# Weight hi/lo splitting for the FFN and second-block units: the low part is made on the Scalar engine and an accumulating Pool-queue DMA instead of on the Vector engine

A Trainium2 kernel in raw Bass, reviewed for correctness before it was run.

## The reference

~~~python
import math
import jax, jax.numpy as jnp
from jax import lax
import numpy as np
D_MODEL = 1024
BATCH = 1
SEQ = 512
DEPTH = 1
CHUNK = 64
N_META = 16
N_HEADS = 8
HEAD_DIM = 64
V_HEAD_DIM = 2 * HEAD_DIM
ATT_QK = N_HEADS * 2 * HEAD_DIM
ATT_V = N_HEADS * V_HEAD_DIM
CONV_CH = D_MODEL
CONV_K = 31
D_FF = 2816
FFN_CONV_K = 3
QB = 128
NEG_INF = -1e30
IN_COLS = 2 * ATT_QK + ATT_V + 2 * CONV_CH + 2 * D_MODEL
def _rms(x, w, eps=1e-6):
    xf = x.astype(jnp.float32)
    y = xf * lax.rsqrt(jnp.mean(xf * xf, axis=-1, keepdims=True) + eps)
    return (y * w.astype(jnp.float32)).astype(x.dtype)
def _layernorm(x, w, b, eps=1e-5):
    xf = x.astype(jnp.float32)
    mu = jnp.mean(xf, axis=-1, keepdims=True)
    xc = xf - mu
    y = xc * lax.rsqrt(jnp.mean(xc * xc, axis=-1, keepdims=True) + eps)
    return (y * w.astype(jnp.float32) + b.astype(jnp.float32)).astype(x.dtype)
def _causal_dwconv(x, w, b):
    k, c = w.shape
    y = lax.conv_general_dilated(
        x, w[:, None, :].astype(x.dtype), window_strides=(1,), padding=[(k - 1, 0)],
        dimension_numbers=('NWC', 'WIO', 'NWC'), feature_group_count=c)
    return y + b.astype(x.dtype)
def _diff_attention(q, k, v, lam, cid):
    b, lp = q.shape[0], q.shape[1]
    nblk = lp // QB
    qf = q.astype(jnp.float32) * (HEAD_DIM ** -0.5)
    kf = k.astype(jnp.float32)
    vf = v.astype(jnp.float32)
    def block(i):
        start = i * QB
        qb = lax.dynamic_slice_in_dim(qf, start, QB, axis=1)
        qc = lax.dynamic_slice_in_dim(cid, start, QB, axis=0)
        s = jnp.einsum('bqhmd,bkhmd->bhmqk', qb, kf)
        mask = cid[None, :] <= qc[:, None]
        p = jax.nn.softmax(jnp.where(mask, s, NEG_INF), axis=-1)
        a = p[:, :, 0] - lam * p[:, :, 1]
        return jnp.einsum('bhqk,bkhe->bqhe', a, vf)
    o = lax.map(block, jnp.arange(nblk))
    return jnp.moveaxis(o, 0, 1).reshape(b, lp, N_HEADS, V_HEAD_DIM)
def first_inputs(seed: int = 0) -> dict:
    key = jax.random.key(seed)
    ks = jax.random.split(key, 24)
    f32 = jnp.float32
    nrm = lambda k, shape, scale: (jax.random.normal(k, shape, f32) * scale)
    gain = lambda k, shape: 1.0 + 0.05 * jax.random.normal(k, shape, f32)
    L = DEPTH
    return {
        "x": nrm(ks[0], (BATCH, SEQ, D_MODEL), 1.0),
        "meta_tokens": nrm(ks[1], (N_META, D_MODEL), 0.5),
        "norm_mix_w": gain(ks[2], (L, D_MODEL)),
        "w_in": nrm(ks[3], (L, D_MODEL, IN_COLS), D_MODEL ** -0.5),
        "lambda_q1": nrm(ks[4], (L, HEAD_DIM), 0.1),
        "lambda_k1": nrm(ks[5], (L, HEAD_DIM), 0.1),
        "lambda_q2": nrm(ks[6], (L, HEAD_DIM), 0.1),
        "lambda_k2": nrm(ks[7], (L, HEAD_DIM), 0.1),
        "subln_w": gain(ks[8], (L, V_HEAD_DIM)),
        "conv_dw_w": nrm(ks[9], (L, CONV_K, CONV_CH), CONV_K ** -0.5),
        "conv_dw_b": nrm(ks[10], (L, CONV_CH), 0.02),
        "conv_ln_w": gain(ks[11], (L, CONV_CH)),
        "conv_ln_b": nrm(ks[12], (L, CONV_CH), 0.02),
        "w_conv_out": nrm(ks[13], (L, CONV_CH, D_MODEL), CONV_CH ** -0.5),
        "w_out": nrm(ks[14], (L, D_MODEL, D_MODEL), D_MODEL ** -0.5),
        "norm_ffn_w": gain(ks[15], (L, D_MODEL)),
        "w_up": nrm(ks[16], (L, D_MODEL, 2 * D_FF), D_MODEL ** -0.5),
        "ffn_dw_w": nrm(ks[17], (L, FFN_CONV_K, 2 * D_FF), FFN_CONV_K ** -0.5),
        "ffn_dw_b": nrm(ks[18], (L, 2 * D_FF), 0.02),
        "w_down": nrm(ks[19], (L, D_FF, D_MODEL), D_FF ** -0.5),
        "norm_final_w": gain(ks[20], (D_MODEL,)),
    }
def first_block(x, meta_tokens, norm_mix_w, w_in, lambda_q1, lambda_k1, lambda_q2, lambda_k2,
              subln_w, conv_dw_w, conv_dw_b, conv_ln_w, conv_ln_b, w_conv_out, w_out,
              norm_ffn_w, w_up, ffn_dw_w, ffn_dw_b, w_down, norm_final_w):
    b, s, d = x.shape
    total = s + N_META
    lp = ((total + QB - 1) // QB) * QB
    meta = jnp.broadcast_to(meta_tokens[None].astype(x.dtype), (b, N_META, d))
    h = jnp.concatenate([meta, x], axis=1)
    h = jnp.pad(h, ((0, 0), (0, lp - total), (0, 0)))
    pos = jnp.arange(lp)
    cid = jnp.where(pos < N_META, 0, (pos - N_META) // CHUNK + 1)
    splits = [ATT_QK, 2 * ATT_QK, 2 * ATT_QK + ATT_V,
              2 * ATT_QK + ATT_V + 2 * CONV_CH, 2 * ATT_QK + ATT_V + 2 * CONV_CH + D_MODEL]
    for l in range(DEPTH):
        lambda_init = 0.8 - 0.6 * math.exp(-0.3 * l)
        n = _rms(h, norm_mix_w[l])
        z = n @ w_in[l]
        q, k, v, glu, g_att, g_conv = jnp.split(z, splits, axis=-1)
        lam = (jnp.exp(jnp.sum(lambda_q1[l].astype(jnp.float32) * lambda_k1[l].astype(jnp.float32)))
               - jnp.exp(jnp.sum(lambda_q2[l].astype(jnp.float32) * lambda_k2[l].astype(jnp.float32)))
               + lambda_init)
        q = q.reshape(b, lp, N_HEADS, 2, HEAD_DIM)
        k = k.reshape(b, lp, N_HEADS, 2, HEAD_DIM)
        v = v.reshape(b, lp, N_HEADS, V_HEAD_DIM)
        o = _diff_attention(q, k, v, lam, cid)
        y_att = (_rms(o, subln_w[l]) * (1.0 - lambda_init)).reshape(b, lp, ATT_V).astype(h.dtype)
        u = glu[..., :CONV_CH] * jax.nn.sigmoid(glu[..., CONV_CH:])
        u = _causal_dwconv(u, conv_dw_w[l], conv_dw_b[l])
        u = jax.nn.silu(_layernorm(u, conv_ln_w[l], conv_ln_b[l]))
        y_conv = u @ w_conv_out[l]
        m = jax.nn.sigmoid(g_att) * y_att + jax.nn.sigmoid(g_conv) * y_conv
        h = h + m @ w_out[l]
        n2 = _rms(h, norm_ffn_w[l])
        up = _causal_dwconv(n2 @ w_up[l], ffn_dw_w[l], ffn_dw_b[l])
        gate, val = jnp.split(up, 2, axis=-1)
        h = h + (jax.nn.silu(gate) * val) @ w_down[l]
    out = _rms(h, norm_final_w)
    return out[:, N_META:N_META + s]
DEPTH_2 = 2
EXPAND = 2
D_MIX = EXPAND * D_MODEL
D_CONV = D_MIX // 2
D_RET = D_MIX - D_CONV
CONV_GROUPS = 8
CONV_K_2 = 3
RET_HEADS = 8
RET_HEAD_DIM = D_RET // RET_HEADS
CHUNK_2 = 128
ROPE_BASE = 10000.0
NORM_EPS = 1e-6
IN_COLS_2 = 4 * D_CONV + 4 * D_RET
def rms_norm(x, g, eps=NORM_EPS):
    xf = x.astype(jnp.float32)
    y = xf * lax.rsqrt(jnp.mean(xf * xf, axis=-1, keepdims=True) + eps)
    return (y * g.astype(jnp.float32)).astype(x.dtype)
def rotary_tables(positions):
    half = RET_HEAD_DIM // 2
    inv_freq = 1.0 / (ROPE_BASE ** (jnp.arange(half, dtype=jnp.float32) / half))
    ang = positions.astype(jnp.float32)[..., None] * inv_freq
    return jnp.cos(ang)[:, :, None, :], jnp.sin(ang)[:, :, None, :]
def apply_rotary(x, cos, sin):
    xf = x.astype(jnp.float32)
    x1, x2 = jnp.split(xf, 2, axis=-1)
    return jnp.concatenate([x1 * cos - x2 * sin, x2 * cos + x1 * sin], axis=-1).astype(x.dtype)
def causal_depthwise_conv(u, w):
    c = u.shape[-1]
    return lax.conv_general_dilated(
        u, w.astype(u.dtype)[:, None, :], window_strides=(1,), padding=[(CONV_K_2 - 1, 0)],
        dimension_numbers=("NWC", "WIO", "NWC"), feature_group_count=c)
def retention_chunkwise(q, k, v, log_gamma):
    b, s, h, dh = q.shape
    n = s // CHUNK_2
    q = q.reshape(b, n, CHUNK_2, h, dh)
    k = k.reshape(b, n, CHUNK_2, h, dh) * (dh ** -0.5)
    v = v.reshape(b, n, CHUNK_2, h, dh)
    idx = jnp.arange(CHUNK_2, dtype=jnp.float32)
    diff = idx[:, None] - idx[None, :]
    causal = diff >= 0
    decay = jnp.where(causal[None], jnp.exp(log_gamma[:, None, None] * jnp.where(causal, diff, 0.0)[None]), 0.0)
    scores = jnp.einsum("bnihd,bnjhd->bnhij", q, k).astype(jnp.float32) * decay
    intra = jnp.einsum("bnhij,bnjhe->bnihe", scores, v.astype(jnp.float32))
    k_w = jnp.exp((CHUNK_2 - 1 - idx)[:, None] * log_gamma[None, :])
    kv = jnp.einsum("bnjhd,bnjhe->nbhde", k.astype(jnp.float32) * k_w[:, :, None],
                    v.astype(jnp.float32))
    chunk_decay = jnp.exp(CHUNK_2 * log_gamma)[None, :, None, None]
    def step(state, kv_n):
        return chunk_decay * state + kv_n, state
    init = jnp.zeros((b, h, dh, dh), jnp.float32)
    _, prev = lax.scan(step, init, kv)
    q_w = jnp.exp((idx + 1.0)[:, None] * log_gamma[None, :])
    cross = jnp.einsum("bnihd,nbhde->bnihe", q.astype(jnp.float32) * q_w[:, :, None], prev)
    return (intra + cross).reshape(b, s, h, dh)
def second_inputs(seed: int = 0) -> dict:
    key = jax.random.key(seed)
    kx, kp, kn1, kw1, kc, kw2, kn2 = jax.random.split(key, 7)
    x = jax.random.normal(kx, (BATCH, SEQ, D_MODEL), jnp.float32)
    offsets = jax.random.randint(kp, (BATCH, 1), 0, 1024, dtype=jnp.int32)
    positions = offsets + jnp.arange(SEQ, dtype=jnp.int32)[None, :]
    pre_norm = 1.0 + 0.05 * jax.random.normal(kn1, (DEPTH_2, D_MODEL), jnp.float32)
    w_in = jax.random.normal(kw1, (DEPTH_2, D_MODEL, IN_COLS_2), jnp.float32) * D_MODEL ** -0.5
    conv_w = jax.random.normal(kc, (DEPTH_2, CONV_K_2, D_CONV), jnp.float32) * CONV_K_2 ** -0.5
    w_out = jax.random.normal(kw2, (DEPTH_2, D_MIX, D_MODEL), jnp.float32) * D_MIX ** -0.5
    post_norm = 1.0 + 0.05 * jax.random.normal(kn2, (DEPTH_2, D_MODEL), jnp.float32)
    return {"x": x, "positions": positions, "pre_norm": pre_norm, "w_in": w_in,
            "conv_w": conv_w, "w_out": w_out, "post_norm": post_norm}
def second_block(x, positions, pre_norm, w_in, conv_w, w_out, post_norm):
    b, s, _ = x.shape
    cos, sin = rotary_tables(positions)
    log_gamma = jnp.log1p(-jnp.exp2(-5.0 - jnp.arange(RET_HEADS, dtype=jnp.float32)))
    cuts = [D_CONV, 2 * D_CONV, 3 * D_CONV, 4 * D_CONV,
            4 * D_CONV + D_RET, 4 * D_CONV + 2 * D_RET, 4 * D_CONV + 3 * D_RET]
    for layer in range(DEPTH_2):
        h = rms_norm(x, pre_norm[layer])
        proj = jnp.einsum("bsd,dp->bsp", h, w_in[layer])
        c_b, c_c, c_x, c_z, r_q, r_k, r_v, r_z = jnp.split(proj, cuts, axis=-1)
        y_conv = c_b * causal_depthwise_conv(c_c * c_x, conv_w[layer])
        y_conv = y_conv * jax.nn.silu(c_z)
        q = apply_rotary(r_q.reshape(b, s, RET_HEADS, RET_HEAD_DIM), cos, sin)
        k = apply_rotary(r_k.reshape(b, s, RET_HEADS, RET_HEAD_DIM), cos, sin)
        v = r_v.reshape(b, s, RET_HEADS, RET_HEAD_DIM)
        ret = retention_chunkwise(q, k, v, log_gamma)
        ret = ret * lax.rsqrt(jnp.mean(ret * ret, axis=-1, keepdims=True) + NORM_EPS)
        y_ret = ret.reshape(b, s, D_RET).astype(h.dtype) * jax.nn.silu(r_z)
        mix = jnp.concatenate([y_conv.astype(h.dtype), y_ret], axis=-1)
        out = jnp.einsum("bse,ed->bsd", mix, w_out[layer])
        x = x + rms_norm(out, post_norm[layer]).astype(x.dtype)
    return x
def setup_inputs(seed=0):
    out = dict(first_inputs(seed))
    for name, value in second_inputs(seed + 1).items():
        if name != "x":
            out[name + "_2"] = value
    return out
def reference(
    x, meta_tokens, norm_mix_w, w_in, lambda_q1, lambda_k1, lambda_q2, lambda_k2, subln_w,
    conv_dw_w, conv_dw_b, conv_ln_w, conv_ln_b, w_conv_out, w_out, norm_ffn_w, w_up, ffn_dw_w,
    ffn_dw_b, w_down, norm_final_w, positions_2, pre_norm_2, w_in_2, conv_w_2, w_out_2,
    post_norm_2,
):
    x = first_block(
        x, meta_tokens, norm_mix_w, w_in, lambda_q1, lambda_k1, lambda_q2, lambda_k2, subln_w,
        conv_dw_w, conv_dw_b, conv_ln_w, conv_ln_b, w_conv_out, w_out, norm_ffn_w, w_up,
        ffn_dw_w, ffn_dw_b, w_down, norm_final_w,
    )
    return second_block(
        x, positions_2, pre_norm_2, w_in_2, conv_w_2, w_out_2, post_norm_2,
    )
_drawn_inputs = setup_inputs
def setup_inputs(seed=0):
    import zlib
    import numpy as np
    out = dict(_drawn_inputs(seed))
    spreads = {}
    factors = {'conv_ln_b': 3.718}
    for name, (base, spread) in spreads.items():
        noise = np.random.default_rng([zlib.crc32(name.encode()), seed]).standard_normal(out[name].shape)
        drawn = base * np.exp(spread * noise) if base else spread * noise
        out[name] = __import__('jax').numpy.asarray(drawn.astype(out[name].dtype))
    for name, factor in factors.items():
        out[name] = (out[name] * factor).astype(out[name].dtype)
    return out
~~~

## The kernel before

This version passed the check below.

Parts that the change does not touch are left out, as marked.

~~~python
import concourse.bass as bass
from concourse import mybir
from contextlib import ExitStack
class Count:
    def __init__(self, sem):
        self.sem, self.n = sem, 0
    def up(self, by):
        self.n += by
        return (self, self.n)
def flat(tokens):
    for t in tokens:
        if isinstance(t, list):
            yield from flat(t)
        elif t is not None:
            yield t
class Line:
    def __init__(self, sem):
        self.count, self.ops = Count(sem), []
    def put(self, after, emit, mark=True):
        token = self.count.up(1) if mark else None
        self.ops.append((list(flat(after)), emit, self.count.sem, 1 if mark else 0))
        return token
    def dma(self, after, dst, src, count):
        token = count.up(16)
        self.ops.append((list(flat(after)), lambda e: e.dma_start(dst, src), count.sem, 16))
        return token
    def play(self, eng):
        reached = {}
        for after, emit, sem, by in self.ops:
            for count, value in after:
                if reached.get(id(count), 0) < value:
                    eng.wait_ge(count.sem, value)
                    reached[id(count)] = value
            instruction = emit(eng)
            if by:
                instruction.then_inc(sem, by)
def kernel_body(
    nc, x, meta_tokens, norm_mix_w, w_in, lambda_q1, lambda_k1, lambda_q2, lambda_k2, subln_w,
    conv_dw_w, conv_dw_b, conv_ln_w, conv_ln_b, w_conv_out, w_out, norm_ffn_w, w_up, ffn_dw_w,
    ffn_dw_b, w_down, norm_final_w, positions_2, pre_norm_2, w_in_2, conv_w_2, w_out_2,
    post_norm_2, decay, shape_consts, out,
):
    F = mybir.dt.float32
    R = mybir.dt.float32r
    I32 = mybir.dt.int32
    ALU = mybir.AluOpType
    ACT = mybir.ActivationFunctionType
    AX = mybir.AxisListType
    D = 1024
    KT = 8
    NM = 16
    T1 = 528
    TQ = 514
    Q0 = 14
    T2 = 512
    NH = 8
    FF = 2816
    NFF = 22
    EPS = 1e-6
    LN_EPS = 1e-5
    LAM_INIT = 0.2
    ctx = ExitStack()
    with ctx:
        BASE = 16512
        LIMIT = 212856
        def at(name, shape, dt, off):
            n = 4
            for s in shape[1:]:
                n *= s
            assert off % 32 == 0 and off + n <= LIMIT, (name, off, n)
# ... lines 71 to 85 left out
        RAW = [at(f"raw{i}", [128, 2048], F, o_raw + 8192 * i) for i in range(3)]
        WHI = [at(f"whi{i}", [128, 1024], R, o_whi + 4096 * i) for i in range(3)]
        WLO = [at(f"wlo{i}", [128, 1024], R, o_wlo + 4096 * i) for i in range(3)]
# ... lines 89 to 119 left out
        H = at("h", [128, KT, T1], F, o_h)
        NHI = at("nhi", [128, KT, T1], R, o_nhi)
        NLO = at("nlo", [128, KT, T1], R, o_nlo)
        NF = at("nf", [128, KT, T1], F, o_nlo)
        C = at("c", [128, KT, TQ], F, o_c)
        CLO = at("clo", [128, KT, TQ], R, o_c)
        U = at("u", [128, KT, 558], F, o_u)
        M = at("m", [128, KT, TQ], F, o_u)
        MLO = at("mlo", [128, KT, TQ], R, o_u)
        K = at("k", [128, NH, T1], F, o_k)
        MHI = at("mhi", [128, KT, T1], R, o_k)
        V = at("v", [128, 5, D], F, o_v)
        Q = at("q", [128, NH, TQ], F, o_q)
        GA = at("ga", [128, NH, TQ], F, o_ga)
        XT = at("xt", [128, 4, D], F, o_k)
        XM = at("xm", [128, D], F, o_k + 16384)
        JUNK = [at(f"junk{i}", [128, D], F, o_q + 4096 * i) for i in range(2)]
        RV = at("rv", [128, D], F, o_ga)
        FA = at("fa", [128, 128], F, o_ga + 4096)
        FB = at("fb", [128, 128], F, o_ga + 4608)
        LAM = at("lam", [128, 4, 64], F, o_ga + 5120)
        FM = at("fm", [128, 128], F, o_v + 16384)
        DG = at("dg", [128, 5, 128], F, o_ga + 6144)
        SG = [at(f"sg{i}", [128, T1], F, o_q + 12224 + 2112 * i) for i in range(2)]
        VT = [at(f"vt{i}", [128, T1], F, o_q + 12224 + 2112 * i) for i in range(2)]
        LNS = at("lns", [128, TQ], F, o_ga + 10304)
        SQ = [at(f"sq{i}", [128, TQ], F, o_ga + 10304 + 2080 * (1 + i)) for i in range(2)]
        LNR = rbc[:, 0:TQ]
        P0 = [at(f"p0_{i}", [128, T1], F, o_nlo + 2112 * i) for i in range(3)]
        P1 = [at(f"p1_{i}", [128, T1], F, o_nlo + 2112 * (3 + i)) for i in range(2)]
        AT = [at(f"at{i}", [128, 5, 128], F, o_nlo + 2112 * 5 + 2560 * i) for i in range(2)]
        OS = [at(f"os{i}", [128, 128], F, o_end + 512 * i if i < 2 else o_nlo + 15680 + 512 * (i - 2)) for i in range(4)]
        OS += [rbc[:, 128 * i:128 * i + 128] for i in range(4)]
        ps_h = ctx.enter_context(nc.psum_tensor("ps", [128, 4096], F))
        P = ps_h[:, :]
        def sem(name):
            return ctx.enter_context(nc.semaphore(name))
        pe, dv, ac, po, sp = Line(sem("pe")), Line(sem("dve")), Line(sem("act")), Line(sem("pool")), Line(sem("sp"))
        def mm(after, o, w, m, start, stop_, mark=False):
            return pe.put(after, lambda e: e.matmul(o, w, m, start=start, stop=stop_), mark)
        def tr(after, o, i, mark=False):
            n = i.shape[0]
            idn = ident[0:n, 0:n]
            return pe.put(after, lambda e: e.transpose(o, i, idn), mark)
        def act(after, o, i, func, **kw):
            return ac.put(after, lambda e: e.activation(o, i, func, **kw))
        def tt(after, o, a, b, op):
            return dv.put(after, lambda e: e.tensor_tensor(o, a, b, op))
# ... lines 168 to 184 left out
                yield
                t = tt([t], a, a, v, ALU.mult)
                yield
                t = stt([t], o, a, 1.5, o, ALU.add, ALU.mult)
            return t
        def rsqrt(after, o, v, a):
            steps = rsqrt_steps(after, o, v, a)
            while True:
                try:
                    next(steps)
                except StopIteration as end:
                    return end.value
        def rsqrt_act(after, o, v, a):
            return newton([act(after, a, v, ACT.Sqrt)], o, v, a)
        def newton(after, o, v, a):
            t = recip(after, o, a)
            t = stt([t], a, o, -0.5, o, ALU.mult, ALU.mult)
            t = tt([t], a, a, v, ALU.mult)
            return stt([t], o, a, 1.5, o, ALU.add, ALU.mult)
        free = [[] for _ in range(8)]
        def claim(*banks):
            return [free[b] for b in banks]
        def release(token, *banks):
            for b in banks:
                free[b] = [token] if not isinstance(token, list) else token
        win = w_in[0]
        plan = []
        def unit(src, slots):
            plan.append((src, slots))
        def cols(w, c0, r0=0, nk=KT, n=256):
            return w[128 * r0:128 * (r0 + nk), c0:c0 + n].rearrange("(k p) c -> p k c", p=128)
        BY_COL = [(0, KT, 0, 128), (0, KT, 128, 256)]
        BY_K = [(0, 4, 0, 256), (4, 8, 0, 256)]
        for j in range(4):
            unit(cols(win, 4096 + 256 * j), BY_K if j == 0 else BY_COL)
            unit(cols(win, 3072 + 256 * j), BY_K if j == 0 else BY_COL)
        for c0 in (1024, 2048, 0):
            for j in range(4):
                unit(cols(win, c0 + 256 * j), BY_COL)
        for c0 in (5120, 5376, 6144, 6400, 6656, 6912, 5632, 5888):
            unit(cols(win, c0), BY_COL)
        for j in range(4):
            unit(cols(w_conv_out[0], 256 * j), BY_COL)
        for j in range(4):
            unit(cols(w_out[0], 256 * j), BY_K)
        GROUPS = [(0, 6), (6, 11)]
        for a, b in GROUPS:
            for j in range(a, b):
                unit(cols(w_up[0], 256 * j), BY_K if j == 0 else BY_COL)
                unit(cols(w_up[0], FF + 256 * j), BY_COL)
            n = b - a
            for j in range(4):
                for i in range(2):
                    unit(cols(w_down[0], 256 * j, 2 * a + n * i, n),
                         [(0, 3, 0, 256), (3, n, 0, 256)])
        swaps, extra = [(1, 2)], {}
        for l in range(2):
            wl = w_in_2[l]
            for j in range(4):
                for g in (4, 5, 6, 7):
                    unit(cols(wl, 1024 * g + 256 * j), BY_K)
                for g in (2, 1, 0, 3):
                    unit(cols(wl, 1024 * g + 256 * j), BY_COL)
            if l == 0:
                for j in range(4):
                    for r0 in (0, 8):
                        unit(cols(w_out_2[l], 256 * j, r0), BY_K)
                n = sum(len(ss_) for _, ss_ in plan)
                extra[n - 1] = extra[n + 3] = 3
                swaps.append((n + 1, n + 2))
            else:
                for k in range(0, 16, 2):
                    unit(cols(w_out_2[l], 0, k, 2, 1024), [(0, 1, 0, 1024), (1, 2, 0, 1024)])
        raw_count = [Count(sem(f"raw{i}")) for i in range(3)]
        loaded, slots = [], []
        for u, (src, ss_) in enumerate(plan):
            for n, box in enumerate(ss_):
                slots.append((u, box, n == len(ss_) - 1))
        for a, b in swaps:
            slots[a], slots[b] = slots[b], slots[a]
        place = []
        for s in range(len(slots)):
            place.append(extra[s] if s in extra else (s - sum(e < s for e in extra)) % 3)
        before = [max((r for r in range(s) if place[r] == place[s]), default=None) for s in range(len(slots))]
        extra_free = []
        ready, gone = [], []
        def load(u, after):
            src = plan[u][0]
            n = src.shape[1] * src.shape[2]
            dst = RAW[u % 3][:, 0:n].rearrange("p (k c) -> p k c", k=src.shape[1])
            t = sp.dma(after, dst, src, raw_count[u % 3])
            loaded.append({k: t for k in range(src.shape[1])})
        def load_half(u, half):
            src = plan[u][0]
            dst = RAW[u][:, 0:2048].rearrange("p (k c) -> p k c", k=KT)
            k = slice(half[0], half[-1] + 1)
            t = sp.dma([], dst[:, k, :], src[:, k, :], raw_count[u] if half[0] else Count(sem(f"early{u}")))
            if half[0] == 0:
                loaded.append({})
            loaded[u][half[0]] = t
        halves = []
        def split_hi(s):
            u, (k0, k1, c0, c1), _ = slots[s]
            src = plan[u][0]
            n = (k1 - k0) * (c1 - c0)
            raw = RAW[u % 3][:, 0:src.shape[1] * src.shape[2]].rearrange("p (k c) -> p k c", k=src.shape[1])
            raw = raw[:, k0:k1, c0:c1]
            hi = WHI[place[s]][:, 0:n].rearrange("p (k c) -> p k c", k=k1 - k0)
            lo = WLO[place[s]][:, 0:n].rearrange("p (k c) -> p k c", k=k1 - k0)
            used = extra_free if place[s] == 3 else []
            if before[s] is not None:
                used = [gone[before[s]]]
            halves.append((hi, lo, raw, act([loaded[u][k0], used], hi, raw, ACT.Copy)))
        def split_lo(s):
            u, _, last = slots[s]
            hi, lo, raw, t_hi = halves[s]
            t_lo = tt([t_hi], lo, raw, hi.bitcast(F), ALU.subtract)
            ready.append((hi, lo, t_lo))
            if last and u + 3 < len(plan):
                load(u + 3, [t_lo])
        def split(s):
            if len(halves) == s:
                split_hi(s)
            split_lo(s)
        taken = [0]
        def take(ahead=2):
            s = taken[0]
            taken[0] += 1
            fill(s + 1 + ahead)
            return ready[s]
        def fill(upto):
            while len(ready) < min(upto, len(slots)) and (before[len(ready)] is None or before[len(ready)] < len(gone)):
                split(len(ready))
        def fill_hi(upto):
            while len(halves) < min(upto, len(slots)) and (before[len(halves)] is None or before[len(halves)] < len(gone)):
                split_hi(len(halves))
        def done(token):
            gone.append(token)
        def products(slot, ks, xh, xl, xtok, dst, after, first, last, base=0):
            hi, lo, t_w = slot
            token = None
            for n, k in enumerate(ks):
                for c, parts in enumerate(dst):
                    wh, wl = hi[:, base + n, 128 * c:128 * c + 128], lo[:, base + n, 128 * c:128 * c + 128]
                    for i, (w, m) in enumerate(((wh, xh), (wh, xl), (wl, xh))):
                        for j, (o, a, b) in enumerate(parts):
                            begins = first and n == 0 and i == 0
                            ends = last and n == len(ks) - 1 and i == 2
                            end = n == len(ks) - 1 and i == 2 and j == len(parts) - 1
                            wait = []
                            if begins and j == 0:
                                wait.append(after[c])
                            if n == 0 and c == 0 and i == 0 and j == 0:
                                wait.append(t_w)
                            if i == 0 and j == 0 and c == 0:
                                wait.append(xtok[k])
                            t = mm(wait, o, w, m[:, k, a:b], begins, ends, mark=end)
                            token = t or token
                            if end:
                                yield token
        def tile_dst(pair, n, x0=0):
            b = 1024 * pair
# ... lines 347 to 354 left out
        def tile(n, xh, xl, xtok, x0=0, midway=None):
            p = next_pair()
            z, dst = tile_dst(p, n, x0)
            slot = take()
            after = [claim(2 * p, 2 * p + 1)]
            if midway:
                list(products(slot, HALVES[0], xh, xl, xtok, [dst], after, True, False))
                midway()
                (t,) = products(slot, HALVES[1], xh, xl, xtok, [dst], after, False, True, base=4)
            else:
                (t,) = products(slot, range(KT), xh, xl, xtok, [dst], after, True, True)
            done(t)
            return z, t, (2 * p, 2 * p + 1)
        def two_tiles(parts, xh, xl, xtok):
            zd, ks = parts
            after = [claim(*banks) for _, _, banks in zd]
            for i, k in enumerate(ks):
                t = list(products(take(), k, xh, xl, xtok, [d for _, d, _ in zd], after, i == 0, i == len(ks) - 1))
                done(t[1])
                loose_run(2)
# ... lines 375 to 381 left out
        HALVES = [range(0, 4), range(4, 8)]
        loose = []
        def loose_run(n):
            for _ in range(min(n, len(loose))):
                loose.pop(0)()
        finished = []
        def whole():
            c_x = [Count(sem(f"x{i}")) for i in range(5)]
            c_rv, c_fm, c_fr, c_lam, c_cst = [Count(sem(n)) for n in ("rv", "fm", "fr", "lamd", "cst")]
            t_fm = ac.dma([], FM[0:KT, :], norm_mix_w[0].rearrange("(k c) -> k c", c=128), c_fm)
            t_x = [sp.dma([], XM[0:NM, :], meta_tokens, c_x[0])]
            for t in range(4):
                t_x.append(sp.dma([], XT[:, t, :], x[0, 128 * t:128 * t + 128, :], c_x[1 + t]))
                if t in (1, 2):
                    load_half(t - 1, HALVES[0])
# ... lines 397 to 401 left out
            for r, n, src in rows:
                t_rv = sp.dma([], RV[r:r + n, :], src, c_rv)
            blocks = ffn_dw_w[0].rearrange("t (j c) -> t j c", c=128)
            sp.dma([], FA[0:44, :], blocks[0], c_fr)
            sp.dma([], FA[44:88, :], blocks[1], c_fr)
            sp.dma([], FB[0:44, :], blocks[2], c_fr)
            sp.dma([], FB[44:88, :], ffn_dw_b[0].rearrange("(j c) -> j c", c=128), c_fr)
            t_fr = sp.dma([], FB[88:89, :], subln_w, c_fr)
            for n, src in enumerate((lambda_q1, lambda_k1, lambda_q2, lambda_k2)):
                t_lm = sp.dma([], LAM[:, n, :], src.to_broadcast([128, 64]), c_lam)
            t_cst = sp.dma([], cst, shape_consts, c_cst)
            load(2, [])
            t_i = po.put([], lambda e: e.memset(ident, 0.0))
            t_id = po.put([t_i], lambda e: e.affine_select(
                out=ident, in_=ident, compare_op=ALU.not_equal, fill=1.0, base=0,
                pattern=[[-1, 128]], channel_multiplier=1))
            t_ones = po.put([], lambda e: e.memset(ones, 1.0))
            t_ones = po.put([], lambda e: e.memset(ones_d, 1.0 / D))
            t_pad = po.put([], lambda e: e.memset(U[:, :, 0:30], 0.0))
            PARTS_X = [(slice(0, 272), (0, 1, 2)), (slice(272, T1), (3, 4))]
            t_s = vset([], ss[:, 0:5], 1.0)
# ... lines 423 to 441 left out
            def put_x(fs, part, bank, t):
                x, n = PARTS_X[part][0], len(fs)
                z = P[:, 512 * bank:512 * bank + n * (x.stop - x.start)].rearrange("p (f c) -> p f c", f=n)
                a = act([t], H[:, fs[0]:fs[0] + n, x], z, ACT.Copy)
# ... lines 446 to 469 left out
            def low_x(f, part):
                x = PARTS_X[part][0]
                xh[part][f].append(tt(xh[part][f], NLO[:, f, x], NF[:, f, x], NHI[:, f, x].bitcast(F), ALU.subtract))
            pairs = [(*tile_dst(p, T1), (2 * p, 2 * p + 1)) for p in range(4)]
            first_tok, first_slot = {}, {}
            def first_part(c, part, k):
                zd = pairs[2 * c:2 * c + 2]
                tok = [[xh[q][f] for q in range(part + 1)] for f in range(KT)]
                t = list(products(first_slot[c], [k], NHI, NLO, tok, [d[part:part + 1] for _, d, _ in zd],
                                  [claim(b[part]) if k == 0 else None for _, _, b in zd], k == 0, k == 7, base=k % 4))
                first_tok[c, part] = t
# ... lines 481 to 657 left out
            for h in range(NH):
                z, t, banks = tile(TQ, NHI, NLO, xtok, Q0)
                t_q[h] = act([t], Q[:, h, :], z, ACT.Copy, scale=0.125)
                release(t_q[h], *banks)
                if h == 0:
# ... lines 663 to 667 left out
            t_e = act([t_l], nx[:, 0:2], na[:, 0:2], ACT.Exp)
            t = tt([t_e], neglam, nx[:, 1:2], nx[:, 0:1], ALU.subtract)
            t_lam = ts([t], neglam, neglam, -LAM_INIT, ALU.add)
            t_ws = ts([t_vec], wsub, cf[:, 176:177], 1.0 - LAM_INIT, ALU.mult)
# ... lines 672 to 676 left out
            def ln_centre(fs):
                for f in fs:
                    if f < KT:
                        t_conv[f] = tt([s["mean"], t_conv[f]], C[:, f, :], C[:, f, :], z3, ALU.subtract)
                        s["q", f] = act([t_conv[f], s.get(("sq", f - 2))], SQ[f % 2], C[:, f, :], ACT.Square)
                    g = f - 1
# ... lines 683 to 688 left out
            SIZES = [128, 128, 128, 128, 2]
# ... lines 690 to 712 left out
            BDQ = ones_d[:, 0:32].rearrange("p (h c) -> p h c", h=NH)
            STS, PW, AM, OM, SQM = [ones_d[0:n, a:b] for n, a, b in
                                    ((NM, 32, 64), (32, 64, 80), (NM, 80, 96), (128, 96, 112), (128, 112, 128))]
            MB = 6 * 512
# ... lines 717 to 779 left out
            def ln_split(fs):
                for f in fs:
# ... lines 782 to 784 left out
                    if g >= 0:
                        t_c[g].append(tt([t_c[g][0]], CLO[:, g, :], C[:, g, :], NHI[:, g, 0:TQ].bitcast(F), ALU.subtract))
            ln_split(range(4))
            PN = P[:, 0:2048].rearrange("p (g m c) -> p g m c", g=2, m=2)
# ... lines 789 to 795 left out
            ORDER = (1, 2, 0, 3)
            QUARTERS = (0, 1, 1, 2)
            EARLY = (0, 0, 1, 1)
# ... lines 799 to 855 left out
            def values(i):
# ... lines 857 to 864 left out
                rr = ast[:, i % 8, 4:5]
                x1 = act([tk, t_a[i], t_ft.get((h - 2, t))], OS[4 * (h % 2) + t], o, ACT.Copy, scale=rr)
                x2 = act([x1], o, o, ACT.Square, scale=rr, accum_out=ss[:, 4 * (h % 4) + t:4 * (h % 4) + t + 1])
                release(x2, b)
                t_o[h, t] = [x1, x2]
# ... lines 870 to 875 left out
            def head_scale(h):
                for j in range(4):
                    o = OS[4 * (h % 2) + j]
                    t_y[h, j] = act([t_r2[h]], o, o, ACT.Copy, scale=rcol[:, 4 * (h % 4) + j:4 * (h % 4) + j + 1])
            t_r2, norm = {}, [iter(())]
            def breath():
# ... lines 882 to 893 left out
            def head_split(h):
                mtok[h].append(tt(mtok[h], MLO[:, h, :], M[:, h, :], MHI[:, h, 0:TQ].bitcast(F), ALU.subtract))
            part = {}
            t_sc = {}
# ... lines 898 to 927 left out
            def attention_step(i):
# ... lines 929 to 933 left out
                if r == 3:
                    t_sc[h] = (pe.count, pe.count.n)
                if r == 2:
                    highest(i)
# ... lines 938 to 958 left out
                if i in minis and i != 2:
                    minis[i]()
                for _ in range(EARLY[i] if i < len(EARLY) else QUARTERS[r] if i < 31 else len(quarters)):
                    if quarters:
                        conv_out_quarter(*quarters.pop(0))
                if i == 2:
                    minis[i]()
                if r == 3:
                    split_hi(len(ready))
                if i >= 4 and r == 0:
                    split_lo(len(ready))
                if r == 2 and h >= 2:
                    for _ in norm[0]:
# ... lines 972 to 981 left out
            def lead_out(*ks):
                for k in ks:
                    if k % 4 == 0:
                        lead["slot"] = take(0)
                    lead["t"] = list(products(lead["slot"], [k], MHI, MLO, mtok, [d for _, d, _ in lead["zd"]],
                                              [claim(*b) if k == 0 else None for _, _, b in lead["zd"]], k == 0, k == 7, base=k % 4))
                    if k == 3:
                        done(lead["t"][1])
            last_tok = []
            def last_head(h):
# ... lines 992 to 999 left out
                a = [tt([t, t_mini[0], t_m[h]], M[:, h, x], M[:, h, x], GA[:, h, x], ALU.add) for t, x in zip(g, xs)]
                hi = [act([t, t_sc[h]], MHI[:, h, x], M[:, h, x], ACT.Copy) for t, x in zip(a, xs)]
                lo = [tt([t], MLO[:, h, x], M[:, h, x], MHI[:, h, x].bitcast(F), ALU.subtract) for t, x in zip(hi, xs)]
                last_tok.extend([[t, u] for t, u in zip(hi, lo)])
            combine(31)
            turn(30)
            values(29)
            for _ in norm[0]:
                pass
            split_lo(len(ready))
            t_e = act([t_exp[31]], nst[:, 1:2], nst[:, 0:1], ACT.Sqrt)
            lead_out(0)
# ... lines 1012 to 1020 left out
            q = act([v, t_e], na[:, c], nx[:, c], ACT.Sqrt)
            split_hi(len(ready))
            lead_out(2)
            head_out(6)
            t_r2[7] = newton([q, v], rcol[:, c], nx[:, c], na[:, c])
            head_scale(7)
            head_sum(6)
            split_lo(len(ready))
            head_split(6)
            lead_out(3, 4)
# ... lines 1031 to 1033 left out
            for n, ((z0, d0, b0), (z1, d1, b1)) in enumerate([lead["zd"]] * 2):
                lead["t", n] = list(products(lead["slot"], [7], MHI, MLO, [None] * 7 + [last_tok[n]], [d0[n:n + 1], d1[n:n + 1]], [None] * 2, False, True, base=3))
            lead["t"] = [[lead["t", n][c] for n in range(2)] for c in range(2)]
            mtok[7] = last_tok
            done(lead["t"][1][1])
            split(len(ready))
            SQF = [at(f"sqf{i}", [128, TQ], F, o_v + 2080 * i) for i in range(2)]
            SUM = at("sum", [128, TQ], F, o_v + 4160)
            SUM2 = at("sum2", [128, TQ], F, o_v + 6240)
            DGF = at("dgf", [128, 5, 128], F, o_v + 8320)
            ZR = [at(f"zr{i}", [128, TQ], F, o_v + 10880 + 2080 * i) for i in range(5)]
            Y = [at(f"y{i}", [128, T2], F, o_v + 21280 + 2048 * i) for i in range(5)]
# ... lines 1046 to 1054 left out
            for j in range(4):
# ... lines 1056 to 1059 left out
                for c, (z, t, banks) in enumerate(zs):
# ... lines 1061 to 1063 left out
                    w = cv[:, f, WFFN:WFFN + 1]
                    b = act([a, t_vec], NHI[:, f, 0:TQ], H[:, f, Q0:T1], ACT.Copy, scale=w)
                    d = stt([b], NLO[:, f, 0:TQ], H[:, f, Q0:T1], w, NHI[:, f, 0:TQ].bitcast(F), ALU.mult, ALU.subtract)
                    ntok[f] = [b, d]
                    add_square(f, H[:, f, Q0:T1], a)
            FAR = at("far", [128, 192], F, o_t)
            o_cs = o_t + 5120 + 8192 + 8192 + 4096 + 4096 + 4160
            COS, SIN = at("cos", [128, T2], F, o_cs), at("sin", [128, T2], F, o_cs + 2048)
            TB = [at(f"tb{i}", [128, T2], F, o_v + 31520 + 2048 * i) for i in range(4)]
            TI = at("ti", [128, T2], I32, o_v + 31520 + 2048 * 4)
            AHI = at("ahi", [128, 12, T2], R, o_c)
            ALO = at("alo", [128, 12, T2], R, o_c + 24576)
            AF = at("af", [128, 12, T2], F, o_c + 24576)
            c_pos = Count(sem("pos"))
            t_pos = sp.dma([ntok], TI, positions_2[0].unsqueeze(0).to_broadcast([128, T2]), c_pos)
            st = {}
            def ffn_stats():
# ... lines 1081 to 1097 left out
            def up_out(z, t, banks, j, atok, jl):
# ... lines 1099 to 1102 left out
                release(a, *banks)
                b = act([a, t_vec, y_used[n]], y, zr[:, 0:T2], ACT.Identity, bias=cf[:, 132 + j:133 + j], scale=cf[:, j:j + 1])
                def taps():
                    c = stt([b], y, zr[:, 1:T2 + 1], cf[:, 44 + j:45 + j], y, ALU.mult, ALU.add)
# ... lines 1107 to 1112 left out
                def meet():
                    if j >= NFF:
# ... lines 1115 to 1117 left out
                        up["h", j] = act([a], AHI[:, jl, :], AF[:, jl, :], ACT.Copy)
                def rest():
                    if j >= NFF:
                        d = tt([up["h", j]], ALO[:, jl, :], AF[:, jl, :], AHI[:, jl, :].bitcast(F), ALU.subtract)
                        atok[jl] = [up["h", j], d]
                step()
                later.append([taps, meet, rest])
                loose_run(1)
            up = {}
            def step():
                for stages in list(later):
                    stages.pop(0)()
                    if not stages:
                        later.remove(stages)
            t_tab = []
            PARTS = (6.28125, 0.0019378662109375, -2.562999725341797e-06, 3.958120942115784e-09, 1.0253376273028358e-11)
# ... lines 1134 to 1136 left out
            def tables():
# ... lines 1138 to 1145 left out
                def sines():
                    t_tab.append(act([tb["t"]], SIN, TB[0], ACT.Sin, scale=cst[:, 1:2]))
                    tb["t"] = act([tb["t"]], TB[2], TB[0], ACT.Sin, scale=0.5)
                loose.append(sines)
                loose.append(lambda: None)
# ... lines 1151 to 1171 left out
            def down_parts(f):
                hx, w = H[:, f, NM:T1], wfp[:, f:f + 1]
                b = act([t_hsum[f], t_w], NHI[:, f, 0:T2], hx, ACT.Copy, scale=w)
                d = stt([b], NLO[:, f, 0:T2], hx, w, NHI[:, f, 0:T2].bitcast(F), ALU.mult, ALU.subtract)
                xtok[f] = [b, d]
            for g, (ja, jb) in enumerate(GROUPS):
# ... lines 1178 to 1199 left out
                if g == 1:
                    t_far = sp.dma([zr_used, y_used], FAR, decay, Count(sem("far")))
                n = jb - ja
                for j in range(4):
# ... lines 1204 to 1206 left out
                    for c, (z, t, banks) in enumerate(zs):
                        f = 2 * j + c
                        loose.append(lambda f=f, z=z, t=t, banks=banks: down_out(f, z, t, banks))
                        if g == 1:
                            loose.append(lambda f=f: down_parts(f))
                            loose.append(lambda f=f: last_sum(f, t_hsum[f]))
            loose_run(len(loose))
            MXH = at("mxh", [128, 16, T2], R, o_c)
            MXL = at("mxl", [128, 16, T2], R, o_c + 32768)
            MXF = at("mxf", [128, 16, T2], F, o_c + 32768)
# ... lines 1217 to 1224 left out
            OSC, VSC = [at(n, [128, 4, NH], F, o_t + 768 + 128 * i) for i, n in enumerate(("osc", "vsc"))]
            off[0] += 1024
            SW = [temp(f"sw{i}", [128, T2]) for i in range(2)]
            KTK = at("ktk", [128, 3, 128], F, off[0] - 4096)
            STATE = at("state", [128, 3, 128], F, off[0] - 4096 + 1536)
            QR = [temp(f"qr{i}", [128, T2]) for i in range(2)]
            KR = [temp(f"kr{i}", [128, T2]) for i in range(2)]
            VTK = temp("vtk", [128, 4, 256])
            SZ = temp("sz", [128, 4, 256])
            OX = at("ox", [128, KT, T2], F, o_t + 5120)
            SD = temp("sd", [128, 4, 128])
            off[0] += 2048
            XA = [temp(f"xa{i}", [128, T2]) for i in range(2)]
            DG2 = at("dg2", [128, 8, 128], F, off[0] - 4096)
            PA = [temp(f"pa{i}", [128, TQ], size=2080) for i in range(2)]
            assert off[0] == o_cs
            R2 = at("r2", [128, T2], F, o_cs + 4096)
            RB = rbc[:, 0:T2]
            OUT = at("outs", [128, 4, D], F, o_nlo)
            PBC = at("pbc", [128, D], F, o_nhi)
            c_pbc = Count(sem("pbc"))
            c_out = [Count(sem(f"out{i}")) for i in range(5)]
            RC = ast.rearrange("p a b -> p (a b)")
            JK = ones_d
            CAUSAL = FAR[:, 0:128].unsqueeze(1).to_broadcast([128, 4, 128])
            GROW, FALL = [FAR[:, c:c + 32].rearrange("p (t h) -> p t h", h=NH) for c in (128, 160)]
            t_x = list(t_hsum.values())
            sd_used = []
            def columns(after, src, bank, c0):
# ... lines 1254 to 1263 left out
            def layer(l):
# ... lines 1265 to 1309 left out
                for p in range(4):
# ... lines 1311 to 1314 left out
                    if l and p == 0:
                        tiles = halves_qk()
                    for name, dst, bb in (("q", QR, b1), ("k", KR, b2)):
                        if l and p == 0:
                            zs = tiles[name]
# ... lines 1320 to 1324 left out
                        for c, (z, t, banks) in enumerate(zs):
                            a = act([t, sw_used[c], sd_used], SW[c][0:64, :], z[64:128, :], ACT.Copy)
                            a = act([a], SW[c][64:128, :], z[0:64, :], ACT.Copy)
                            b = tt([a, t_tab, qk_used.get((name, c))], dst[c], z, COS, ALU.mult)
                            release(b, *banks)
                            if c:
                                t_rot[name, 0] = sw_used[0] = tt(rot, dst[0], dst[0], SW[0], ALU.add)
                            rot = [b, tt([a], SW[c], SW[c], SIN, ALU.mult)]
                            if l == 1 and p == 0 and name == "k" and c == 0:
                                fill(taken[0] + 3)
                        t_rot[name, 1] = sw_used[1] = tt(rot, dst[1], dst[1], SW[1], ALU.add)
                    sd_free = [sw_used]
                    t_vt, t_sz = [], []
                    def leave_v():
                        for t in range(4):
                            z = P[:, 512 * bv[t]:512 * bv[t] + 256]
                            for c in range(2):
                                x, h = slice(128 * c, 128 * c + 128), 2 * p + c
                                a = act([fin["v", t], st["vsc"], vz_used], VTK[:, t, x], z[:, x], ACT.Copy, scale=VSC[:, t, h:h + 1])
                                t_vt.append(a)
                            release(a, bv[t])
                    fin, bv, bz = {}, b3 + b4, b1 + b2
                    for name, bb in (("v", bv), ("z", bz)):
                        for half in HALVES:
                            hi, lo, t_w2 = take()
                            loose_run(4)
                            for k in half:
                                for i, (x_, w_) in enumerate(((NHI, hi), (NLO, hi), (NHI, lo))):
                                    for t in range(4):
                                        b = bb[t]
# ... lines 1355 to 1365 left out
                    for t in range(4):
                        a = act([fin["z", t], st["rc"], vz_used], SZ[:, t, :], P[:, 512 * bz[t]:512 * bz[t] + 256], ACT.Silu, scale=RC[:, t:t + 1])
                        t_sz.append(a)
                        release(a, bz[t])
# ... lines 1370 to 1469 left out
            TWO = [slice(0, 256), slice(256, 512)]
# ... lines 1471 to 1705 left out
        def _(eng):
            sp.play(eng)
            for count, value in finished:
                eng.wait_ge(count.sem, value)
_INS = ['x', 'meta_tokens', 'norm_mix_w', 'w_in', 'lambda_q1', 'lambda_k1', 'lambda_q2', 'lambda_k2', 'subln_w',
        'conv_dw_w', 'conv_dw_b', 'conv_ln_w', 'conv_ln_b', 'w_conv_out', 'w_out', 'norm_ffn_w', 'w_up', 'ffn_dw_w',
        'ffn_dw_b', 'w_down', 'norm_final_w', 'positions_2', 'pre_norm_2', 'w_in_2', 'conv_w_2', 'w_out_2',
        'post_norm_2']
_OUTS = [((1, 512, 1024), 'float32')]
def _shape_constants():
# ... lines 1716 to 1724 left out
    small[:, 0] = np.tile(freq.astype(np.float32), 2)
# ... lines 1726 to 1731 left out
def kernel(**inputs):
# ... lines 1733 to 1738 left out
    for name, value in [(n, inputs[n]) for n in _INS] + list(_shape_constants().items()):
        a = _np.ascontiguousarray(value)
        arrays[f"in_{name}_dram"] = a
        args.append(nc.dram_tensor(f"in_{name}_dram", a.shape, _mybir.dt.from_np(a.dtype), kind="ExternalInput").ap())
    for i, (shape, dtype) in enumerate(_OUTS):
        dt = _mybir.dt.from_np(_np.dtype(dtype))
        args.append(nc.dram_tensor(f"out_{i}_dram", shape, dt, kind="ExternalOutput").ap())
# ... lines 1746 to 1749 left out
~~~

## The change

Each weight slot is split into a rounded float32r high part and a float32r remainder for three-product matmuls. From the first `w_up` unit onward, the remainder is no longer a Vector subtract. The Scalar engine writes the negated high part into `lo`, and a gpsimd DMA with `accum_op=ALU.add` adds the raw weights onto it. This takes one full pass over the weights off the Vector engine, with one completion semaphore per slot place (`c_rest`).

~~~diff
--- before.py
+++ after.py
@@ -19,11 +19,11 @@
     def put(self, after, emit, mark=True):
         token = self.count.up(1) if mark else None
         self.ops.append((list(flat(after)), emit, self.count.sem, 1 if mark else 0))
         return token
-    def dma(self, after, dst, src, count):
+    def dma(self, after, dst, src, count, **kw):
         token = count.up(16)
-        self.ops.append((list(flat(after)), lambda e: e.dma_start(dst, src), count.sem, 16))
+        self.ops.append((list(flat(after)), lambda e: e.dma_start(dst, src, **kw), count.sem, 16))
         return token
     def play(self, eng):
         reached = {}
         for after, emit, sem, by in self.ops:
@@ -226,8 +226,9 @@
         for j in range(4):
             unit(cols(w_conv_out[0], 256 * j), BY_COL)
         for j in range(4):
             unit(cols(w_out[0], 256 * j), BY_K)
+        up_units = len(plan)
         GROUPS = [(0, 6), (6, 11)]
         for a, b in GROUPS:
             for j in range(a, b):
                 unit(cols(w_up[0], 256 * j), BY_K if j == 0 else BY_COL)
@@ -282,8 +283,9 @@
             if half[0] == 0:
                 loaded.append({})
             loaded[u][half[0]] = t
         halves = []
+        c_rest = [Count(sem(f"rest{i}")) for i in range(4)]
         def split_hi(s):
             u, (k0, k1, c0, c1), _ = slots[s]
             src = plan[u][0]
             n = (k1 - k0) * (c1 - c0)
@@ -297,9 +299,13 @@
             halves.append((hi, lo, raw, act([loaded[u][k0], used], hi, raw, ACT.Copy)))
         def split_lo(s):
             u, _, last = slots[s]
             hi, lo, raw, t_hi = halves[s]
-            t_lo = tt([t_hi], lo, raw, hi.bitcast(F), ALU.subtract)
+            if u < up_units:
+                t_lo = tt([t_hi], lo, raw, hi.bitcast(F), ALU.subtract)
+            else:
+                t_neg = act([t_hi], lo, hi.bitcast(F), ACT.Copy, scale=-1.0)
+                t_lo = po.dma([t_neg], lo, raw, c_rest[place[s]], accum_op=ALU.add)
             ready.append((hi, lo, t_lo))
             if last and u + 3 < len(plan):
                 load(u + 3, [t_lo])
         def split(s):
~~~

## The check

The check is the build for the chip, then a run in the instruction-level simulator with its race detector on. The run must end, and the outputs must be finite and agree with the reference within bounds. The ways it can end:

A. it passes
B. a data race: two accesses to the same memory (SBUF, PSUM or DRAM) that nothing orders, a PSUM bank conflict among them
C. a semaphore race: a wait that different increments can meet, or an increment or clear that is not ordered with a wait and can change what the wait sees
D. deadlock or hang: instructions wait on each other for ever, whether the build finds the cycle, the simulator stops, or the run times out
E. NaN or inf turns up in an output or on the way
F. wrong values: finite, but they differ from the reference by more than the check allows
G. a read of memory that was never written or still holds another tile's data, or an access out of bounds
H. the build refuses the kernel: no space, an operand or instruction that the hardware rules do not allow, or a check of the builder such as low-precision accumulation
I. the chip stops the program with an error

## The review, before the run

**RAW reuse (highest risk).** Each unit owns one `RAW[u % 3]` buffer and has two slots (`BY_COL`, `BY_K`, the `w_down` boxes, or the last `w_out_2` boxes). Each slot reads its own part of the buffer. The buffer is refilled by `if last and u + 3 < len(plan): load(u + 3, [t_lo])`, which waits only for the last slot's token.

Before the change both `t_lo` tokens came from `dv`, an in-order engine with one counting semaphore. Waiting for the second subtract therefore covered the first.

Now the first slot's read of `raw` is a DMA counted on `c_rest[place[s-1]]` and the second's is on `c_rest[place[s]]`. In the ordinary rotation these are different semaphores, because place is slot index modulo 3. The `sp` wait names only the second.

Possible indirect cover for the first DMA:
- The second DMA waits for `t_neg`, which waits for ACT's high copy, which waits for `gone[before[s]]`. That is the PE token of slot s-3, not s-1.
- The PE token of slot s-1 does imply its DMA is complete. With `take(ahead=2)`, however, slot s is split while slot s-2 is being taken, so the s-1 products are not yet emitted. ACT cannot have waited on them.
- Earlier waits on `sp` cover only earlier units' last slots.
- Issue order on the Pool queue is the only remaining relation. The Trainium skill's DMA page says that placing DMAs on one engine or queue does not order them, and that the completion semaphore is the ordering to use. Its description of SWDGE completion increments gives some physical comfort, but no wait in the code expresses it.

Concretely, at u = `up_units` the first half's accumulate reads `RAW[u % 3][:, k0:k1, c0:c1]`. `load(u + 3)` writes the whole buffer, and no wait connects the two. The pattern repeats for nearly every later unit. The DMAs are usually issued a slot period apart, so values may come out right, but a happens-before detector should report the pair.

**lo buffer.** ACT writes `lo` after `t_hi`, which already waited for the place's previous PE reader or for `extra_free`. The DMA waits for `t_neg`, and PE waits for the DMA through `t_w`. Safe. `hi` is covered by the same chain.

**Raw arrival.** Pool waits for `t_neg`, which follows ACT's wait on `loaded[u][k0]`. Safe.

**Semaphore counts.** Each DMA adds 16. A second DMA on the same `c_rest[i]` needs PE to finish the previous slot of that place, and PE first waited for the earlier DMA. One is in flight per semaphore, and four counters cover places 0 to 3. About 236 slots over three main places gives roughly 1,260 at the end. Safe.

**Deadlock.** Every token in `after` was created by an operation emitted earlier, so emission order is a valid schedule. The new ACT and Pool operations keep that property.

**Boundary at `up_units`.** It is taken after the `w_out` units, so earlier units stay on DVE. The first ACT write to a DVE-written `lo` is ordered by the PE token. Safe.

**Shapes.** `lo` and the `raw` slice are both `[128, k, c]` with at most 1024 elements per partition. The strided source has runs of at least 512 bytes.

**Dtypes and legality.** The destination is float32r and the source is float32, so this is a cast plus an accumulate. Both features belong to SWDGE, and the DMA is on `po`. Whether the builder accepts the two together into float32r is a lesser doubt.

**Numerics.** `scale=-1.0` is exact, and `-hi + raw` equals the old subtract if the add happens before rounding. If the source were rounded first, `lo` would collapse to zero and precision would drop.

The place deserving least trust is `load(u + 3, [t_lo])`, because one DMA token no longer stands for both readers.

Chances: A 0.15, B 0.60, C 0.02, D 0.01, E 0.01, F 0.06, G 0.01, H 0.13, I 0.01.

Forecast: B

## The result

The version passed the check. It also gave the right result on a Trainium2 chip.

## Which parts matter

Each of these was run through the same check:

- the change without its part at lines 301 to 301 (from `t_lo = tt([t_hi], lo, raw, hi.bitcast(F), ALU.subtract)`) of the kernel before: passed the check

## Why

The change passed and also gave the right result on a chip. The run without the part at line 301 restores the Vector subtract. It shows only that the added `**kw`, `up_units` and `c_rest` do no harm by themselves. The rest is read from the code.

**Refill of `RAW`.** Both halves of a unit read one buffer, and `load(u + 3, [t_lo])` names only the last half's DMA.
- Slots are split in order, and both DMAs go through `po.dma`, so the first half is always issued first. The swap `(n + 1, n + 2)` moves a second half later but never ahead of its own first half.
- The danger is a write after a read: the refill must not overtake the first half's read of `raw`.
- The Trainium skill's page "DMA: Bandwidth & Descriptors" says three things that close it. Within one queue of one engine, when a later descriptor completes, an earlier one has finished reading. A Pool-issued DMA has all 16 engines post to its semaphore, whatever its shape. Each increment is a strongly ordered write that lands after that engine's earlier writes.
- So a full 16 from the second DMA also covers the first one's reads.
- The Scalar engine's own reads of `raw` are covered too. The second DMA waits for `t_neg`, which follows both high copies in that engine's order.

A path on which only some engines post, or issuing the halves in the other order, could remove this cover (not run).

**`hi` and `lo`.** For a place used before, `used = [gone[before[s]]]` makes the Scalar engine wait for the matmuls that last read it; the first use of place 3 waits for `extra_free` instead. The chain is then `act([t_hi], lo, ...)`, the DMA after `[t_neg]`, and the matmuls after `t_w`. In the code printed, nothing else touches `lo` while the accumulate reads and rewrites it. Dropping `[t_neg]` would let the add meet old bytes (not run).

**Semaphores.** `c_rest[place[s]]` has one DMA in flight. The next slot of that place starts only after the matmuls that waited for the previous DMA. The changed part has 236 slots: 44 for `w_up`, 32 for `w_down`, 128 for the second block's inputs and 32 for its outputs. Two of them use place 3, so 78 fall on each other place and each of those three counts ends at 1,248. One shared counter would let increments of neighbouring slots stand in for each other (not run).

**Legality and numbers.** Accumulate and cast both belong to the Pool queue, and this DMA is issued there. `scale=-1.0` negates exactly, and adding `raw` gives the old difference if the add precedes the rounding.

The evidence does not settle how the race detector treats two DMAs of one queue, so the reason for its silence is inferred. It also does not show the error size, so the pass alone does not prove that the add comes before the rounding to float32r.

## On a chip

The chip run reported above was right, but one right run cannot show that the refill of `RAW` never overtakes the first half's read. That rests on the completion rules of the Trainium skill's page "DMA: Bandwidth & Descriptors", since the refill's wait does not name the first half's semaphore.

## The review in hindsight

The forecast was B, and the version passed. The step that went wrong is "Issue order on the Pool queue is the only remaining relation. The Trainium skill's DMA page says that placing DMAs on one engine or queue does not order them".

The rule cited there concerns a DMA that reads what an earlier DMA writes. The hazard in question was the opposite kind: a refill that overwrites bytes an earlier DMA reads. For that, the same page says that when a later descriptor completes, the earlier one in the same queue of that engine has finished reading. It also says that a Pool-issued DMA is counted by all 16 engines.

The review came close when it granted that the completion increments give "some physical comfort". It did not work that through, and assumed that a detector would ignore queue order, which nothing shown supports. The line `t_lo = po.dma(...)`, used for both halves, together with the in-order splitting, would have shown, with those rules, that the second token covers the first half's read.

The other checks stand: the chain over `lo`, one DMA in flight per `c_rest` counter, and the absence of a deadlock.

## What to carry to other kernels

When work moves from an engine to DMAs with several semaphores, check every place where one token used to stand for all earlier work of that engine. Decide first whether the hazard is a read or a write by the earlier DMA, because a later data descriptor's completion in the same queue of the same engine covers the earlier one's read but not its write, while the semaphore increment, a strongly ordered write, lands after that engine's earlier writes too. Then check which engines post to the semaphore: all 16 for a Pool-issued DMA, but only those used for one issued from SP or ACT. Where the cover is implicit, waiting for both tokens states it plainly.
